# A change to a kernel

A Trainium2 kernel in Tile. Each change is traced through the code before it is run; then its result is given, and at the end why.

## The inputs

From the reference program:

~~~python
D_MODEL = 1024
BATCH = 1
SEQ = 512
DEPTH = 2
CHUNK = 64
N_A = max(1, DEPTH // 2)
N_B = DEPTH - N_A
GDN_HEADS = 8
GDN_HEAD_DIM = 128
GDN_WIDTH = GDN_HEADS * GDN_HEAD_DIM
CONV_WIDTH = 4
SB_HEADS = 16
SB_HEAD_DIM = 64
SB_WIDTH = SB_HEADS * SB_HEAD_DIM
Q_BLOCK = 128
EPS = 1e-6
DEPTH_2 = 1
ATT_HEADS = 16
ATT_KV_HEADS = 2
ATT_HEAD_DIM = 64
WINDOW = 128
ROPE_DIM = ATT_HEAD_DIM // 4
ROPE_THETA = 500000.0
ML_HEADS = 8
ML_QK_DIM = 64
ML_V_DIM = 128
ML_CHUNK = 64
GATE_CAP = 15.0
PEER_HEADS = 8
PEER_KEY_DIM = 128
N_KEYS = 128
N_EXPERTS = N_KEYS * N_KEYS
PEER_TOPK = 16
PEER_TOKEN_BLOCK = 128
ATT_Q_W = ATT_HEADS * ATT_HEAD_DIM
ATT_KV_W = ATT_KV_HEADS * ATT_HEAD_DIM
ML_QK_W = ML_HEADS * ML_QK_DIM
ML_V_W = ML_HEADS * ML_V_DIM
IN_SPLITS = (ATT_Q_W, ATT_KV_W, ATT_KV_W, ML_QK_W, ML_QK_W, ML_V_W, ML_HEADS, ML_HEADS, ML_V_W, D_MODEL, D_MODEL)
IN_WIDTH = ATT_Q_W + 2 * ATT_KV_W + 2 * ML_QK_W + 2 * ML_V_W + 2 * ML_HEADS + 2 * D_MODEL
def setup_inputs(seed=0):
    out = dict(first_inputs(seed))
    for name, value in second_inputs(seed + 1).items():
        if name != "x":
            out[name + "_2"] = value
    return out
def setup_inputs(seed=0):
    import zlib
    import numpy as np
    out = dict(_drawn_inputs(seed))
    spreads = {}
    factors = {'norm_g': 3.134,
     'o_gain_a': 4.105,
     'kv_norm_g': 5.047,
     'b_ada_kv': 3.674,
     'k_gain': 8.0,
     'q_gain_b': 8.0,
     'ml_i_bias_2': 64.0,
     'q_norm_gain_2': 37.782,
     'k_norm_gain_2': 33.661,
     'attn_sinks_2': 64.0,
     'ml_out_norm_gain_2': 30.4,
     'norm1_gain_2': 2.878,
     'norm2_gain_2': 8.0}
    for name, (base, spread) in spreads.items():
        noise = np.random.default_rng([zlib.crc32(name.encode()), seed]).standard_normal(out[name].shape)
        drawn = base * np.exp(spread * noise) if base else spread * noise
        out[name] = __import__('jax').numpy.asarray(drawn.astype(out[name].dtype))
    for name, factor in factors.items():
        out[name] = (out[name] * factor).astype(out[name].dtype)
    return out
~~~

## The kernel

This version passes the check below. Parts that the changes do not touch are left out, as marked.

~~~python
# ... lines 1 to 5 stand in the diff
from concourse import mybir
from concourse._compat import with_exitstack
F32 = mybir.dt.float32
F32R = mybir.dt.float32r
I32 = mybir.dt.int32
U32 = mybir.dt.uint32
BF16 = mybir.dt.bfloat16
AF = mybir.ActivationFunctionType
ALU = mybir.AluOpType
AX = mybir.AxisListType
P = 128
T = 512
D = 1024
KC = D // P
NT = T // P
# ... lines 21 to 25 left out
class Net:
    def __init__(self, ctx, tc, a, dump=None):
        self.ctx, self.tc, self.nc, self.a = ctx, tc, tc.nc, a
        self._dump = dump
        self.const = ctx.enter_context(tc.tile_pool(name="const", bufs=1))
        self.xp = ctx.enter_context(tc.tile_pool(name="xp", bufs=1))
        self.psst = ExitStack()
        self.ps = self.psst.enter_context(tc.tile_pool(name="ps", bufs=2, space=bass.MemoryType.PSUM))
        self.uid = 0
        self.rms, self.spare = None, []
        self.wstack = ExitStack()
        ctx.callback(self.wstack.close)
        self.ring(2, 3, 2)
    def dump(self, name, ap):
        if self._dump and name in self._dump:
            self.nc.sync.dma_start(self._dump[name], ap)
    def ring(self, blocks, raw, split, part=KC):
# ... lines 43 to 46 left out
        self.ws = self.wstack.enter_context(self.tc.tile_pool(name=f"ws{self.uid}", bufs=split, side="right"))
    def pj(self):
        if self.spare:
            tag = self.spare.pop(0)
            if tag != "pj":
                return self.pg(tag)
        self.uid += 1
        return self.ps.tile([P, 512], F32, tag="pj", name=f"pj{self.uid}")
    def psum(self, stack, **bufs):
        self.uid += 1
        self.pp = stack.enter_context(self.tc.tile_pool(name=f"pp{self.uid}", bufs=1, space=bass.MemoryType.PSUM))
        self.pbufs = bufs
        self.tag = next(iter(bufs))
    def pg(self, tag=None):
        self.uid += 1
        tag = tag or self.tag
        return self.pp.tile([P, 512], F32, tag=tag, name=f"{tag}{self.uid}", bufs=self.pbufs[tag])
# ... lines 64 to 75 left out
    def split(self, h, l, src, ea=None, eb=None):
        nc = self.nc
        if ea is None:
            nc.scalar.activation(h, src, AF.Copy)
        else:
            ea.tensor_copy(h, src)
        return (eb or nc.vector).tensor_tensor(l, src, h.bitcast(F32), op=ALU.subtract)
    def mm3(self, out, lh, ll, rh, rl, start, stop):
        mm = self.nc.tensor.matmul
        mm(out, lh, rh, start=start, stop=False)
        mm(out, lh, rl, start=False, stop=False)
        mm(out, ll, rh, start=False, stop=stop)
    def colsum(self, out, sq, n, first=True, last=True):
        for i in range(NT):
            self.nc.tensor.matmul(out[:, i:i + 1], sq[:, i * P:(i + 1) * P], self.ones[:, :1], start=first and i == 0,
                                  stop=last, skip_group_check=True)
    def rsqrt(self, pool, src, shape, scale, name, bufs=None):
        nc = self.nc
        n = math.prod(shape)
        v = pool.tile([P, n], F32, tag=f"rv{n}", name=f"rv_{name}", **({} if bufs is None else {"bufs": bufs}))
        nc.vector.tensor_scalar(v, src, scale, EPS, op0=ALU.mult, op1=ALU.add)
        nc.gpsimd.tensor_tensor(v, v, self.mhalf[:, :n], op=ALU.pow)
        return v
    def rows_of(self, cols, psum=None):
        p = self.pg(psum)
        for i in range(NT):
            self.nc.tensor.transpose(p[:, i * P:(i + 1) * P], cols[:, i:i + 1].to_broadcast([P, P]), self.ident)
        return p
# ... lines 104 to 109 left out
        self.ident, self.ones, sel = self.load_const(const, ("id", "one", "sel"))
# ... lines 111 to 123 left out
        t = tp.tile([P, D], F32, tag="ada", name="c_tanh")
        nc.scalar.activation(t, c, AF.Tanh, scale=0.5)
# ... lines 126 to 128 left out
    def ada(self, pool, w, j, bias, out, off=False):
        nc = self.nc
        self.uid += 1
        raw = pool.tile([P, D], F32, tag="ada", name=f"ada{self.uid}")
        nc.sync.dma_start(raw, w[j])
        if not off:
            return lambda: nc.vector.tensor_tensor_reduce(raw, raw, self.c_rep, 1.0, bias, ALU.mult, ALU.add, out)
        def two():
            nc.gpsimd.tensor_tensor(raw, raw, self.c_rep, op=ALU.mult)
            nc.scalar.activation(raw, raw, AF.Copy, accum_out=out)
            nc.vector.tensor_tensor(out, out, bias, op=ALU.add)
        return two
    def rstd(self, pool, xT, name, psum=None):
        nc = self.nc
        v, self.rms = self.rms, None
        if v is None:
            sums = [None, None]
            for k in range(KC):
                sq = pool.tile([P, T], F32, tag="sq", name=f"sq_{name}{k}", bufs=KC if name == "l0" else 3)
                sums[k % 2] = self.square(xT[:, k], sq, sums[k % 2], nc.gpsimd if k % 2 else nc.vector)
            v = self.mean(sums, name)
        return self.rows_of(v, psum)
    def square(self, x, sq, before, eng):
        self.nc.scalar.activation(sq, x, AF.Square)
        if before is not None:
            eng.tensor_tensor(sq, sq, before, op=ALU.add)
        return sq
    def mean(self, sq, name):
        p = self.pj()
        for n, s in enumerate(sq):
            self.colsum(p, s, 1, n == 0, n == len(sq) - 1)
        return self.rsqrt(self.const, p[:, :NT], [NT], 1.0 / D, name)
    def modnorm(self, pool, xT, r, scale, shift, H, L, name, tag="n", bufs=None):
        for k in range(KC):
            self.modnorm_block(pool, xT, r, scale, shift, H, L, name, k, tag, bufs)
    def modnorm_block(self, pool, xT, r, scale, shift, H, L, name, k, tag="n", bufs=None):
        nc = self.nc
        n = pool.tile([P, T], F32, tag=tag, name=f"n_{name}{k}", **({} if bufs is None else {"bufs": bufs}))
        if shift is None:
            nc.vector.scalar_tensor_tensor(n, xT[:, k], scale[:, k:k + 1], r, op0=ALU.mult, op1=ALU.mult)
        else:
# ... lines 170 to 175 stand in the diff
        raws = []
        for j in range(n):
            raw = self.wr.tile([P, KC, P], F32, tag="raw", name=f"wr{self.uid}_{j}")
            nc.sync.dma_start(raw[:, ks], w[j0 + j][:, ks])
            raws.append(raw)
        parts = {}
        def at(k):
            f = k // self.part
            if f not in parts:
                fs = slice(max(f * self.part, ks.start), min((f + 1) * self.part, ks.stop))
                wh = self.ws.tile([P, self.blocks, self.part, P], F32R, tag="wh", name=f"wh{self.uid}")
                wl = self.ws.tile([P, self.blocks, self.part, P], F32R, tag="wl", name=f"wl{self.uid}")
                o = slice(fs.start - f * self.part, fs.stop - f * self.part)
                for j, raw in enumerate(raws):
                    self.split(wh[:, j, o], wl[:, j, o], raw[:, fs], eb=nc.gpsimd if self.uid % 9 else nc.vector)
                parts[f] = wh, wl
            wh, wl = parts[f]
# ... lines 193 to 198 stand in the diff
            at = self.wtile(w, j0 + g, n, ks)
            if self.part == KC:
                for k in range(ks.start, ks.stop):
                    at(k)
            for j in range(n):
                p = self.pj()
# ... lines 205 to 211 stand in the diff
            n = min(2, nblk - g)
            at = self.wtile(w, j0 + g, n)
            for i2 in range(0, NT, 2):
                p = self.pj()[:, :2 * n * P].rearrange("p (i c) -> p i c", i=2)
                for i in range(2):
                    tt = slice((i2 + i) * P, (i2 + i + 1) * P)
                    for k in range(KC):
                        self.mm3(p[:, i].rearrange("p (j c) -> p j c", j=n), H[:, k, tt], L[:, k, tt], *at(k), k == 0, k == KC - 1)
                cb(g, n, i2, p)
    def proj_small(self, w16, act, cb):
        H, L = act
        p = self.pg()
        for i in range(NT):
            for k in range(KC):
                self.mm3(p[:, i * 16:(i + 1) * 16], H[:, k, i * P:(i + 1) * P], L[:, k, i * P:(i + 1) * P],
# ... lines 227 to 232 stand in the diff
            src = x_in(j) if first else held.pop(j)
            out = x_out[:, j] if last else src
            if gate is None:
                nc.vector.tensor_tensor(out, src, p, op=ALU.add)
            else:
                nc.vector.scalar_tensor_tensor(out, p, gate[:, j:j + 1], src, op0=ALU.mult, op1=ALU.add)
            held[j] = out
# ... lines 240 to 246 stand in the diff
def _layout_cols(widths):
    o = 0
    for name, w in widths:
        COLS[name] = (o, w)
        o += w
    return o
_layout_cols([("norm_g", 16), ("b_ada", 48), ("kv_norm_g", 8), ("b_ada_kv", 16),
              ("conv_w", 96), ("o_gain", 1), ("k_gain", 1), ("q_gain", 1),
              ("norm1", 8), ("qn", 64), ("kn", 64), ("ml_gain", 8), ("norm2", 8),
              ("alog", 1), ("dtb", 1), ("mib", 1), ("mfb", 1), ("sink", 16), ("invf", 8)])
# ... lines 257 to 267 stand in the diff
        H_, DH = 8, 128
        self.mods = self.const.tile([P, 64], F32, name="mods")
        m = lambda o, n=8: self.mods[:, o:o + n]
# ... lines 271 to 277 stand in the diff
            ac = st.enter_context(tc.tile_pool(name="g_adac", bufs=1))
            hH = hp.tile([P, KC, T], F32R, tag="hH", name="hH")
            hL = hp.tile([P, KC, T], F32R, tag="hL", name="hL")
            act = (hH, hL)
            w = a["w_in_a"]
            rts = ExitStack()
            rt = rts.enter_context(tc.tile_pool(name="g_rt", bufs=1))
            with tc.tile_pool(name="g_t", bufs=2) as tmp, tc.tile_pool(name="g_ada0", bufs=self.A0) as ap0:
                xT = self.xtile("x0")
                self.ada_setup(ac, ap)
# ... lines 288 to 297 stand in the diff
                    if k % 2 == 0:
                        for cb, (p, raw) in first.items():
                            nc.sync.dma_start(raw[:, k:k + 2], w[cb][:, k:k + 2])
                        if k == 0:
                            nc.sync.dma_start(w16[0], a["w16_a"])
                            self.split(w16[1], w16[2], w16[0])
                    for j in (8 + k, k):
                        self.ada(ap0, a["w_ada"][0], j, self.col("b_ada", j, 1), self.mod0[:, j:j + 1], j in self.OFF)()
                    nc.vector.scalar_tensor_tensor(sc[:, k:k + 1], self.mod0[:, 8 + k:9 + k], 1.0, self.col("norm_g", k, 1),
                                                   op0=ALU.add, op1=ALU.mult)
                    self.modnorm_block(tmp, xT, r, sc, self.mod0[:, :8], hH, hL, "l0", k)
                    for cb, (p, raw) in first.items():
                        if k % 2 == 0:
                            parts[cb] = [tmp.tile([P, 2, P], F32R, tag=f"w0{s}", name=f"w0{s}{cb}_{k}", bufs=self.WB) for s in "hl"]
                            self.split(*parts[cb], raw[:, k:k + 2], eb=nc.gpsimd)
                        wh, wl = parts[cb]
# ... lines 314 to 320 stand in the diff
            pb, pa = pba[0:8], pba[32:40]
            G, beta, beg, kd, t1, t2, rm = (rt.tile([8, T], F32, name=f"r_{n}") for n in ("G", "beta", "beg", "kd", "t1", "t2", "rm"))
            dtb = self.col("dtb")[:8]
            nea = rw.tile([8, 1], F32, name="nea")
            nc.scalar.activation(nea, self.col("alog")[:8], AF.Exp)
            nc.scalar.activation(t1, pa, AF.Abs, bias=dtb)
            nc.scalar.activation(t1, t1, AF.Exp, scale=-1.0)
            nc.scalar.activation(t1, t1, AF.Ln, bias=1.0)
            nc.vector.tensor_scalar(t2, pa, dtb, 0.0, op0=ALU.add, op1=ALU.max)
# ... lines 330 to 336 left out
            nc.vector.tensor_tensor(kd.rearrange("p (n c) -> p n c", c=64), Gc[:, :, 63:64].to_broadcast([8, 8, 64]), Gc,
                                    op=ALU.subtract)
            nc.scalar.activation(kd, kd, AF.Exp)
            nc.scalar.activation(beta, pb, AF.Tanh, scale=0.5)
            nc.vector.tensor_scalar(beta, beta, 0.5, 0.5, op0=ALU.mult, op1=ALU.add)
            nc.vector.tensor_tensor(beg, beta, t2, op=ALU.mult)
            pc = self.pg("n")
            for q, rr in enumerate((G, beta, beg, kd)):
                for i in range(NT):
                    nc.tensor.transpose(pc[:, (q * NT + i) * 8:(q * NT + i + 1) * 8], rr[:, i * P:(i + 1) * P], self.ident[:8, :8])
            gcol = rw.tile([P, 4, NT, 8], F32, name="gcol")
            nc.vector.tensor_copy(gcol, pc[:, :4 * NT * 8].rearrange("p (q i h) -> p q i h", q=4, i=NT))
            rr = rw.tile([P, T], F32R, name="rr")
            nc.vector.memset(rr.bitcast(F32), 0.0)
            self.split(rr[0:8], rr[32:40], G)
            self.split(rr[64:72], rr[96:104], beta)
            rts.close()
            self.hs = st.enter_context(tc.tile_pool(name="g_hs", bufs=1))
            hd = st.enter_context(tc.tile_pool(name="g_hd", bufs=1))
# ... lines 356 to 361 left out
            def conv(cb, p):
                t = hd.tile([P, T], F32, tag="y", name=f"y{cb}", bufs=self.YB)
                cw = lambda j: cwh[:, j * 24 + cb:j * 24 + cb + 1]
                nc.scalar.activation(t, p, AF.Identity, scale=cw(3))
                for s in (1, 2, 3):
                    nc.vector.scalar_tensor_tensor(t[:, s:], p[:, :T - s], cw(3 - s), t[:, s:], op0=ALU.mult, op1=ALU.add)
                th = hd.tile([P, T], F32, tag="th", name=f"th{cb}", bufs=2)
                nc.scalar.activation(th, t, AF.Tanh)
                nc.vector.scalar_tensor_tensor(t, th, 1.0, t, op0=ALU.add, op1=ALU.mult)
                y[cb] = t
            def silu_z(cb, p):
                t = hd.tile([P, T], F32, tag="z", name=f"z{cb}", bufs=4)
                nc.scalar.activation(t, p, AF.Tanh, scale=0.5)
                nc.vector.scalar_tensor_tensor(t, t, 1.0, p, op0=ALU.add, op1=ALU.mult)
                y[24 + cb] = t
            late = [(w_, j0 + j, bias[:, j:j + 1], o[:, j:j + 1]) for w_, j0, n, bias, o in (
                (a["w_ada"][0], 16, 8, self.col("b_ada", 16, 8), self.mod0[:, 16:24]),
                (a["w_ada_kv"], 0, 16, self.col("b_ada_kv"), self.modk),
                (a["w_ada"][1], 0, 24, self.col("b_ada", 24, 24), self.mod1)) for j in range(n)]
            came = [self.ada(ap, *late.pop(0)) for _ in range(2)]
            owed = [0.0]
            def aside(ins):
                owed[0] += self.RATE
                if owed[0] < 1:
                    return
                owed[0] -= 1
                if came:
                    with tc.issue_after(ins.ins):
                        came.pop(0)()
# ... lines 391 to 430 stand in the diff
    def rep(self, j, rr):
# ... lines 432 to 445 stand in the diff
        sq = new("sq", [T], 2)
        pk = self.pg()
        for i in range(NT):
            nc.tensor.transpose(pk[:, i * P:(i + 1) * P], k[:, i * P:(i + 1) * P], self.ident)
        for i in range(NT):
            tt = slice(i * P, (i + 1) * P)
            nc.scalar.activation(sq[:, tt], pk[:, tt], AF.Square, accum_out=ss[:, i:i + 1])
        nc.vector.tensor_scalar(ss, ss, EPS, None, op0=ALU.add)
# ... lines 454 to 480 stand in the diff
                tt = slice((i2 + i) * P, (i2 + i + 1) * P)
                for j, x in enumerate((kb, q)):
# ... lines 483 to 511 stand in the diff
            if lv > 1:
                pW = self.pg()
                for i in range(NT):
                    nc.tensor.transpose(pW[:, i * P:(i + 1) * P], X[:, i], self.ident)
                XT = new(f"XT{v}", [NT, P])
                nc.scalar.copy(XT, v4(pW))
            pY = self.pg()
            for i in range(NT):
# ... lines 520 to 544 stand in the diff
            pr, qr = slice(b * 64, b * 64 + 64), slice(64 - b * 64, 128 - b * 64)
            R, pS = ps[:, b * 256:b * 256 + P], ps[:, b * 256 + P:b * 256 + 256]
            if S is not None:
# ... lines 548 to 553 stand in the diff
                if S is None:
                    nc.vector.tensor_copy(S2, pS)
# ... lines 556 to 563 stand in the diff
            nc.scalar.activation(u[:, i], o[:, i], AF.Square, accum_out=ss[:, i:i + 1])
        for _ in range(2):
            nc.vector.tensor_tensor(ss, ss, rq, op=ALU.mult)
# ... lines 567 to 572 stand in the diff
DH_SCALE = float(128 ** -0.5)
class Sb(Gdn):
    def headnorm(self, pool, name, gain, out, after=None, swap=None):
        nc = self.nc
        xs = {}
        def cb(g, n, i2, p):
            w = 2 * n
            x = pool.tile([P, T], F32, tag="nsq", name=f"nsq_{name}{g}_{i2}", bufs=3)[:, :w * 128]
            x = x.rearrange("p (i a b) -> p i a b", i=2, b=64)
            pv = p.rearrange("p i (a b) -> p i a b", b=64)
            nc.scalar.activation(x, pv, AF.Square)
            ss = pool.tile([P, 2, w], F32, tag=f"nss{w}", name=f"nss_{name}{g}_{i2}")
            nc.vector.tensor_reduce(ss, x, axis=AX.X, op=ALU.add)
            r = self.rsqrt(pool, ss.rearrange("p i a -> p (i a)"), [2 * w], 1.0 / 64, f"{name}{g}_{i2}")
            r = r.rearrange("p (i a) -> p i a", i=2).unsqueeze(3).to_broadcast([P, 2, w, 64])
            nc.vector.tensor_tensor(x, pv, r, op=ALU.mult)
            if after is not None:
                after(x, i2)
            xs[i2] = x
            if i2 < NT - 2:
                return
            for j in range(n):
                for which in (0, 1)[:1 if swap is None else 2]:
                    pT = self.pg(self.TT)
                    for t2 in range(0, NT, 2):
                        src = xs[t2][:, :, 2 * j:2 * j + 2]
                        if which:
                            sw = pool.tile([P, 2, 2, 64], F32, tag="nsw", name=f"nsw_{name}{g}_{t2}")
                            for e in range(2):
                                nc.gpsimd.tensor_copy(sw[:, :, e], src[:, :, 1 - e])
                            src = sw
                        for i in range(2):
                            t0 = (t2 + i) * P
                            nc.tensor.transpose(pT[:, t0:t0 + P], src[:, i].rearrange("p a b -> p (a b)"), self.ident)
                    nc.scalar.activation(swap if which else out(g + j), pT, AF.Copy, scale=gain)
        return cb
    def sb(self, x1):
        nc, tc, a = self.nc, self.tc, self.a
        with ExitStack() as st:
            self.ring(2, self.R1, *self.S1)
            self.psum(st, l=6)
            self.TT = "l"
            hp = st.enter_context(tc.tile_pool(name="s_h", bufs=1))
            kv = st.enter_context(tc.tile_pool(name="s_kv", bufs=1))
            wk = st.enter_context(tc.tile_pool(name="s_wk", bufs=2))
            big = lambda tag, name: hp.tile([P, KC, T], F32R, tag=tag, name=name)
            kH, kL, hH, hL = big("kH", "kH"), big("kL", "kL"), big("hH1", "hH1"), big("hL1", "hL1")
# ... lines 620 to 637 left out
            oH, oL = big("kH", "oH1"), big("kL", "oL1")
            z = {}
            def silu_z(j, p):
                t = z[j] = wk.tile([P, T], F32, tag="z1", name=f"z1_{j}", bufs=3)
                nc.vector.tensor_scalar(t, p, -80.0, None, op0=ALU.max)
                nc.scalar.activation(t, t, AF.Exp, scale=-1.0)
                nc.scalar.activation(t, t, AF.Ln, bias=1.0)
                nc.scalar.activation(t, t, AF.Exp, scale=-1.0)
                nc.vector.tensor_tensor(t, t, p, op=ALU.mult)
# ... lines 647 to 661 left out
    def sb_pair(self, wk, j, kT, qT, v, idr, sbm, nui, nones):
        nc = self.nc
        mm = nc.tensor.matmul
# ... lines 665 to 677 left out
        new = lambda tag, n, dt=F32, bufs=1: wk.tile([P, bank[n].shape[1]], dt, tag=tag, name=f"{tag}_{n}_{j}", bufs=bufs)
# ... lines 679 to 705 left out
class Second(Sb):
# ... lines 707 to 734 left out
    def rope(self, pool, cos, sin, gain, w):
        nc = self.nc
        def after(x, i2):
# ... lines 738 to 742 left out
            x1, x2 = x[:, :, :, 0:8], x[:, :, :, 8:16]
# ... lines 744 to 748 left out
    def window_pair(self, wk, j, qT, kTx, v, wmask, idr, aH, aL):
        nc = self.nc
        mm = nc.tensor.matmul
# ... lines 752 to 754 left out
        for t2 in range(0, NT, 2):
# ... lines 756 to 758 left out
            for e in range(2):
                L = self.pg("l").rearrange("p (i s) -> p i s", i=2)
# ... lines 761 to 802 left out
    def gate_rows(self, rows, rw, tmp, act):
# ... lines 804 to 822 left out
        nc.scalar.activation(t, t, AF.Exp, scale=-1.0)
# ... lines 824 to 842 left out
        bc = lambda ap: ap.unsqueeze(2).to_broadcast([8, 8, 64])
        nc.vector.tensor_tensor(ch(M), ch(M), bc(mp), op=ALU.max)
        wi, ws = row("wi"), row("ws")
        nc.vector.tensor_tensor(ch(wi), bc(mp), ch(M), op=ALU.subtract)
        nc.scalar.activation(wi, wi, AF.Exp)
        nc.vector.tensor_tensor(ch(ws), ch(av), bc(ml), op=ALU.subtract)
        nc.scalar.activation(ws, ws, AF.Exp)
        nc.vector.tensor_tensor(b, b, M, op=ALU.add)
        nc.scalar.activation(b, b, AF.Exp, scale=-2.0)
# ... lines 852 to 857 left out
        gcol = rw.tile([P, 3, NT, 8], F32, name="mcol")
        nc.vector.tensor_copy(gcol, pc[:, :3 * NT * 8].rearrange("p (q i h) -> p q i h", q=3, i=NT))
        rr = rw.tile([P, T], F32R, name="mrr")
# ... lines 861 to 867 left out
    def mlstm_pair(self, wk, j, qT, kT, mv, gcol, rr, selp, dcm, mo, hH, hL):
        nc = self.nc
        mm = nc.tensor.matmul
        v4 = lambda t: t.rearrange("p (i c) -> p i c", i=NT)
        new = lambda tag, shape, bufs=2: wk.tile([P] + shape, F32, tag=tag, name=f"{tag}_{j}", bufs=bufs)
# ... lines 873 to 884 left out
        kw = new("mkw", [NT, 2, 64])
# ... lines 886 to 903 left out
        at = lambda i, e: num[(2 * i + e) // 3][:, (2 * i + e) % 3]
# ... lines 905 to 948 left out
    def second(self, x):
        nc, tc, a = self.nc, self.tc, self.a
        w = a["w_in"]
        with ExitStack() as st:
            hp = st.enter_context(tc.tile_pool(name="c_h", bufs=1))
            ct = st.enter_context(tc.tile_pool(name="c_c", bufs=1))
            big = lambda tag, name, dt=F32R: hp.tile([P, KC, T], dt, tag=tag, name=name)
            hH, hL = big("hH2", "hH2"), big("hL2", "hL2")
# ... lines 957 to 960 left out
            rw = st.enter_context(tc.tile_pool(name="m_rw", bufs=1))
# ... lines 962 to 970 left out
            with ExitStack() as s1:
                self.TT = "t"
                self.psum(s1, l=3, x=1, t=1, pt=1)
                wk = s1.enter_context(tc.tile_pool(name="c_wk", bufs=2))
                c1 = s1.enter_context(tc.tile_pool(name="c_c1", bufs=1))
# ... lines 976 to 997 left out
                def gates(c0, out, todo, n):
                    def gate(j, p):
# ... lines 1000 to 1002 left out
                    if n:
                        j0 = todo[0]
# ... lines 1005 to 1007 left out
                for j2 in range(0, 8, 2):
# ... lines 1009 to 1012 left out
                    if j2 == 2:
                        gcol, rr, selp = self.gate_rows(mix, rw, c1, act)
# ... lines 1015 to 1017 left out
            with ExitStack() as s2:
# ... lines 1019 to 1021 left out
                wk = s2.enter_context(tc.tile_pool(name="m_wk", bufs=2))
# ... lines 1023 to 1033 left out
                    g[j] = gp.tile([P, T], F32, tag="gate", name=f"gate{j}")
# ... lines 1035 to 1058 left out
class Peer(Second):
    NH, K = 8, 16
# ... lines 1061 to 1066 left out
    def peer(self, x, out, dense, sparse):
        nc, tc, a = self.nc, self.tc, self.a
        NH, K = self.NH, self.K
# ... lines 1070 to 1072 left out
        with ExitStack() as st:
# ... lines 1074 to 1078 left out
            s1 = ExitStack()
# ... lines 1080 to 1090 left out
            qT = s1.enter_context(tc.tile_pool(name="p_q", bufs=1)).tile([P, NH, T], F32, name="pqT")
            with tc.tile_pool(name="p_t", bufs=2) as tmp:
# ... lines 1093 to 1105 left out
            wk = s1.enter_context(tc.tile_pool(name="p_wk", bufs=1))
# ... lines 1107 to 1109 left out
            def fill(share):
# ... lines 1111 to 1124 left out
            gate, d1, d2 = self.peer_pick(wk, i0, qT, keys, small)
# ... lines 1126 to 1133 left out
            G = []
            for i in dense:
                gate, d1, d2 = self.peer_pick(wk, i, qT, keys, small)
# ... lines 1137 to 1144 left out
            self.combine(st, x, dense, i0, G, out, wait)
# ... lines 1146 to 1153 left out
    def peer_pick(self, wk, i, qT, keys, small):
        nc = self.nc
        NH, K = self.NH, self.K
        new = lambda tag, shape, dt=F32, bufs=1: wk.tile([P] + shape, dt, tag=tag, name=f"{tag}_{i}", bufs=bufs)
        ts, ti = new("ts", [NH, 2, K], bufs=2), new("ti", [NH, 2, K], U32)
        for h4 in range(0, NH, 4):
            for p in range(2):
                pr = slice(p * 64, p * 64 + 64)
                ps = self.pg("s")
# ... lines 1163 to 1179 left out
        gate = new("gate", [NH, K], bufs=2)
# ... lines 1181 to 1183 left out
        nc.vector.tensor_reduce(sm, gate, axis=AX.X, op=ALU.add)
        nc.vector.reciprocal(sm, sm)
        nc.vector.tensor_tensor(gate, gate, sm.unsqueeze(2).to_broadcast([P, NH, K]), op=ALU.mult)
# ... lines 1187 to 1250 left out
        for _ in range(n):
# ... lines 1252 to 1272 left out
        return h, l, self.split(h, l, raw, eb=eb)
    def activations(self, j, N, eb):
        wh, wl, ins = self.table("down", j, eb)
        pa = self.pj()[:, :N]
        for k in range(KC):
            ks = slice(k * P, (k + 1) * P)
# ... lines 1279 to 1282 left out
    def combine(self, st, x, dense, i0, G, out, wait):
        nc, tc = self.nc, self.tc
        mm = nc.tensor.matmul
        JG, TG, ND = self.JG, self.TG, len(dense)
        N = ND * P
        wk = st.enter_context(tc.tile_pool(name="p_k", bufs=2))
        more = st.enter_context(tc.tile_pool(name="p_raw2", bufs=3, reuse_waits="tile"))
        banks = lambda name, bufs: st.enter_context(
            tc.tile_pool(name=name, bufs=bufs, space=bass.MemoryType.PSUM, reuse_waits="tile"))
# ... lines 1292 to 1302 left out
        done = 0
        rest = len(self.gs)
        v = lambda t: t.rearrange("p (z g t) -> p z g t", z=ND, t=TG)
        for j in range(P):
# ... lines 1307 to 1325 left out
            done = (j + 1) * rest // P
# ... lines 1327 to 1346 left out
    B = []
# ... lines 1348 to 1379 left out
    parts = [col(i["norm_g"]), col(i["b_ada"]), col(i["kv_norm_g"]), col(i["b_ada_kv"]),
             col(i["conv_w_a"][0]), col(i["o_gain_a"]), col(two(i["k_gain"])), col(two(i["q_gain_b"])),
             col(i["norm1_gain_2"]), row(i["q_norm_gain_2"]), row(i["k_norm_gain_2"]),
             col(i["ml_out_norm_gain_2"]), col(i["norm2_gain_2"]),
             short(i["a_log_a"]), short(i["dt_bias_a"]), short(i["ml_i_bias_2"]), short(i["ml_f_bias_2"]),
             row(i["attn_sinks_2"]), row(INV_FREQ)]
    return np.ascontiguousarray(np.concatenate(parts, axis=1))
# ... lines 1387 to 1399 left out
    A = {"consts": consts(), "cols": columns(i), "xT": np.ascontiguousarray(i["x"][0].T), "c": i["c"]}
# ... lines 1401 to 1404 left out
        A[n] = blocks(i[n][0])
# ... lines 1406 to 1409 left out
        A[n] = blocks(i[n + "_2"][0])
# ... lines 1411 to 1430 left out
~~~

## The check

Each version is built for the chip and then run in the instruction-level simulator with its race detector on. The run must end, and the outputs must be finite and agree with the reference within bounds. A version can fail by a data race, a semaphore race, a deadlock, NaN or inf, wrong values, a read of memory that it has not written, or a refusal by the build. The simulator fills memory that was never written with NaN and refuses most reads of bytes that still belong to an earlier tile. Tile gives a tile its slot at its first write; tiles of one tag take their slots in the order in which the code first writes them, while other ready work may be reordered; a deadlock over slots is found when the kernel is built.

## Change 1, to the kernel above

~~~diff
--- before.py
+++ after.py
@@ -1,5 +1,5 @@
 import math
-from contextlib import ExitStack
+from contextlib import ExitStack, contextmanager
 import numpy as np
 import concourse.bass as bass
 import concourse.tile as tile
@@ -170,6 +170,18 @@
             nc.vector.tensor_tensor(n, xT[:, k], r, op=ALU.mult)
             nc.scalar.activation(n, n, AF.Identity, scale=scale[:, k:k + 1], bias=shift[:, k:k + 1])
         self.split(H[:, k], L[:, k], n, eb=nc.gpsimd if k % 2 else nc.vector)
+    @contextmanager
+    def in_order(self):
+        tc, bb = self.tc, self.nc.cur_bb.bb
+        n = len(bb.instructions)
+        yield
+        last = None
+        for i in list(bb.instructions)[n:]:
+            if i.engine == mybir.EngineType.PE:
+                if last is not None:
+                    tc.add_manual_dep(i, last.name, mybir.DependencyInfo(
+                        mybir.DependencyClass.NoSync, mybir.DependencyReason.DATA), reason="in_order")
+                last = i
     def wtile(self, w, j0, n=2, ks=slice(0, KC)):
         nc = self.nc
         self.uid += 1
@@ -193,6 +205,9 @@
             return wh[:, :n, k % self.part], wl[:, :n, k % self.part]
         return at
     def proj_T(self, w, j0, nblk, act, cb, ks=slice(0, KC)):
+        for _ in self.proj_steps(w, j0, nblk, act, cb, ks):
+            pass
+    def proj_steps(self, w, j0, nblk, act, cb, ks=slice(0, KC)):
         H, L = act
         for g in range(0, nblk, self.blocks):
             n = min(self.blocks, nblk - g)
@@ -205,7 +220,9 @@
                 for k in range(ks.start, ks.stop):
                     wh, wl = at(k)
                     self.mm3(p, wh[:, j], wl[:, j], H[:, k], L[:, k], k == ks.start, k == ks.stop - 1)
-                cb(g + j, p)
+                    if k == ks.stop - 1:
+                        cb(g + j, p)
+                    yield
     def proj_tok(self, w, j0, nblk, act, cb):
         H, L = act
         for g in range(0, nblk, 2):
@@ -227,6 +244,9 @@
                          w16[0][:, k], w16[1][:, k], k == 0, k == KC - 1)
         cb(p[:, :NT * 16].rearrange("p (i c) -> p i c", i=NT))
     def residual(self, w, act, gate, x_in, x_out, scratch=None, parts=(slice(0, KC),)):
+        for _ in self.residual_steps(w, act, gate, x_in, x_out, scratch, parts):
+            pass
+    def residual_steps(self, w, act, gate, x_in, x_out, scratch=None, parts=(slice(0, KC),)):
         nc = self.nc
         held = {}
         def cb(j, p, first, last):
@@ -240,7 +260,7 @@
             if last:
                 held["sq"] = self.square(out, src if scratch is None else scratch(j), held.get("sq"), nc.vector)
         for ks in parts:
-            self.proj_T(w, 0, KC, act, lambda j, p: cb(j, p, ks is parts[0], ks is parts[-1]), ks=ks)
+            yield from self.proj_steps(w, 0, KC, act, lambda j, p, ks=ks: cb(j, p, ks is parts[0], ks is parts[-1]), ks=ks)
         self.uid += 1
         self.rms = self.mean([held["sq"]], f"x{self.uid}")
 COLS = {}
@@ -257,11 +277,12 @@
 class Gdn(Net):
     SPARE_SB, SPARE_2, SPARE_P = "pj pj l l", "pj pj l l", "pj pj s s"
     RAW, SB_, PART = 3, 3, 2
-    FIRST, OFF, A0, WB, SPARE_0, SQ = (0, 8, 16), (), 12, 6, "v0", 8
+    FIRST, OFF, A0, WB = (0, 8, 16, 1, 9), (), 10, 10
     SP = 5
     YB = 8
-    EARLY_A, EARLY_OUT = (slice(0, 7), slice(7, 8)), (slice(0, 6), slice(6, 8))
-    RATE, LV = 1.0, 100
+    EARLY_A, EARLY_OUT = (slice(0, 6), slice(6, 8)), (slice(0, 6), slice(6, 8))
+    RATE = 1.0
+    FILL, PREP = 2.0, 1.0
     S1, S2, S3, R1 = (3, 4), (6, 2), (3, 4), 3
     def gdn(self):
         nc, tc, a = self.nc, self.tc, self.a
@@ -271,7 +292,7 @@
         self.mod0, self.mod1, self.modk = m(0, 24), m(24, 24), m(48, 16)
         with ExitStack() as st:
             self.ring(1, self.RAW, self.SB_, self.PART)
-            self.psum(st, n=2, v0=1, v1=1, s0=1, s1=1)
+            self.psum(st, n=6)
             hp = st.enter_context(tc.tile_pool(name="g_h", bufs=1))
             rw = st.enter_context(tc.tile_pool(name="g_rows", bufs=1))
             ap = st.enter_context(tc.tile_pool(name="g_ada", bufs=2))
@@ -288,10 +309,10 @@
                 for k in range(KC):
                     (nc.sync if k % 2 else nc.scalar).dma_start(xT[:, k], a["xT"][k * P:(k + 1) * P, :])
                 first = {cb: (p, tmp.tile([P, KC, P], F32, name=f"w0_{cb}", bufs=1)) for cb, p in zip(
-                    self.FIRST, (self.pj(), self.pj(), self.pg("s0"), self.pg("v0"), self.pg("v1")))}
+                    self.FIRST, (self.pj(), self.pj(), self.pg("n"), self.pg("n"), self.pg("n")))}
                 w16 = [tmp.tile([P, KC, 40], dt, name=f"w16{n}", bufs=1) for n, dt in (("", F32), ("h", F32R), ("l", F32R))]
                 r = self.rstd(tmp, xT, "l0", psum="n")
-                pba = self.pg("s1")
+                pba = self.pg("n")
                 sc = rw.tile([P, KC], F32, name="sc0")
                 parts = {}
                 for k in range(KC):
@@ -314,7 +335,6 @@
                         self.mm3(p, wh[:, k % 2], wl[:, k % 2], hH[:, k], hL[:, k], k == 0, k == KC - 1)
                     self.mm3(pba[:40], w16[1][:, k], w16[2][:, k], hH[:, k], hL[:, k], k == 0, k == KC - 1)
                 first = {cb: p for cb, (p, _) in first.items()}
-            self.spare = self.SPARE_0.split()
             dcm, strm, *lvs, lv0t = self.load_const(rw, ("dcm", "str", "lv0", "lv1", "lv2", "lv3", "lv4", "lv5", "lv0t"))
             self.masks = dcm, strm, lvs, lv0t
             oT = self.xtile("oT")
@@ -391,40 +411,101 @@
                 if late:
                     came.append(self.ada(ap, *late.pop(0), True))
             self.aside = aside
-            def project(h):
-                for cb in range(h, 32, 8):
-                    done = (lambda j, p: conv(cb, p)) if cb < 24 else lambda j, p: silu_z(h, p)
+            def project(*cbs):
+                for cb in cbs:
+                    done = (lambda j, p, cb=cb: conv(cb, p)) if cb < 24 else lambda j, p, cb=cb: silu_z(cb - 24, p)
                     if cb in first:
                         done(0, first[cb])
                     else:
-                        self.proj_T(w, cb, 1, act, done)
-            project(0)
-            for h in range(H_):
-                self.gdn_head(hd, h, y.pop(h), y.pop(8 + h), y.pop(16 + h), y.pop(24 + h), gcol, rr, oT)
-                if h + 1 < H_:
-                    project(h + 1)
-            self.dump("oT", oT)
-            while late or came:
-                if came:
-                    came.pop(0)()
-                if late:
-                    came.append(self.ada(ap, *late.pop(0), len(late) % self.LV != 0))
-            oH = hp.tile([P, KC, T], F32R, tag="hH", name="oH")
-            oL = hp.tile([P, KC, T], F32R, tag="hL", name="oL")
-            for k in range(KC):
-                self.split(oH[:, k], oL[:, k], oT[:, k])
-            x1 = {}
+                        yield from self.proj_steps(w, cb, 1, act, done)
             def x_in(j):
                 t = hd.tile([P, T], F32, tag="y", name=f"xi{j}", bufs=self.YB) if j < self.YB else \
                     hd.tile([P, T], F32, tag="z", name=f"xi{j}", bufs=4)
                 nc.scalar.dma_start(t, a["xT"][j * P:(j + 1) * P, :])
                 return t
+            x1, heads, o_ = {}, {}, {}
             class Out:
                 def __getitem__(_, at):
                     if not x1:
                         x1[0] = self.xtile("x1")
                     return x1[0][at]
-            self.residual(a["w_out_a"], (oH, oL), self.mod0[:, 16:24], x_in, Out(), parts=self.EARLY_A)
+            def prep(h):
+                t = heads[h] = {}
+                return self.gdn_prep(hd, h, t, *(y.pop(n + h) for n in (0, 8, 16)), gcol, rr)
+            def split_o(*ks):
+                if not o_:
+                    o_["H"] = hp.tile([P, KC, T], F32R, tag="hH", name="oH")
+                    o_["L"] = hp.tile([P, KC, T], F32R, tag="hL", name="oL")
+                for k in ks:
+                    self.split(o_["H"][:, k], o_["L"][:, k], oT[:, k])
+            def tail(h):
+                yield from self.gdn_tail(h, heads.pop(h), y.pop(24 + h), oT)
+                if h + 2 >= H_:
+                    split_o(h)
+            def run(gen, n=10 ** 6):
+                for _ in range(n):
+                    if next(gen, self) is self:
+                        break
+            def weave(main, fill, n, skip=0):
+                main, owed, at = list(main), 0.0, 0
+                while main:
+                    for g in list(main):
+                        if next(g, self) is self:
+                            main.remove(g)
+                            continue
+                        at += 1
+                        if at > skip:
+                            owed += n
+                            run(fill, int(owed))
+                            owed -= int(owed)
+            def both(*gens):
+                gens = list(gens)
+                while gens:
+                    for g in list(gens):
+                        if next(g, self) is self:
+                            gens.remove(g)
+                        else:
+                            yield
+            with self.in_order():
+                run(project(0, 8, 16, 1, 9))
+                f = project(17, 24)
+                weave([prep(0)], f, 2)
+                run(f)
+                f = project(25)
+                weave([prep(1)], f, 1)
+                run(f)
+                tails = []
+                for h in range(0, H_, 2):
+                    last = h + 2 == H_
+                    if last:
+                        split_o(*range(h - 2))
+                        fill = self.residual_steps(a["w_out_a"], (o_["H"], o_["L"]), self.mod0[:, 16:24],
+                                                   x_in, Out(), parts=self.EARLY_A)
+                    else:
+                        fill = project(8 + h + 2, h + 2, 16 + h + 2, 8 + h + 3, h + 3, 16 + h + 3)
+                    weave([*tails, *(self.gdn_inverse(hd, h + e, heads[h + e]) for e in range(2))],
+                          fill, *((0.8, 12) if last else (self.FILL, 0)))
+                    rec = [self.gdn_recur(h + e, heads[h + e]) for e in range(2)]
+                    tails = [tail(h + e) for e in range(2)]
+                    if last:
+                        weave(rec, fill, 0.5)
+                        while late or came:
+                            if came:
+                                came.pop(0)()
+                            if late:
+                                came.append(self.ada(ap, *late.pop(0), True))
+                        for g in tails:
+                            run(g, 1)
+                        run(fill, 12)
+                        weave(tails, fill, 0)
+                        run(fill)
+                    else:
+                        run(fill)
+                        fill = both(prep(h + 2), prep(h + 3), project(24 + h + 2, 24 + h + 3))
+                        weave(rec, fill, self.PREP)
+                        run(fill)
+                        for g in tails:
+                            run(g, 1)
             x1 = x1[0]
             self.dump("x1", x1)
         return x1
@@ -432,14 +513,15 @@
         p = self.pg()
         self.nc.tensor.matmul(p, self.selr[:, j:j + 1].to_broadcast([P, P]), rr, start=True, stop=True)
         return p
-    def gdn_head(self, hd, h, q, k, v, z, gcol, rows, oT):
+    def gdn_tiles(self, hd, h):
+        new = lambda tag, shape, bufs=1: hd.tile([P] + shape, F32, tag=tag, name=f"{tag}{h}", bufs=bufs)
+        late = lambda tag, shape, bufs=1: self.hs.tile([P] + shape, F32, tag=tag, name=f"{tag}{h}", bufs=bufs)
+        return new, late, lambda t: t.rearrange("p (i c) -> p i c", i=NT)
+    def gdn_prep(self, hd, h, t, q, k, v, gcol, rows):
         nc = self.nc
         dcm, strm, lvs, lv0t = self.masks
         mm = nc.tensor.matmul
-        self.tag = "n"
-        new = lambda tag, shape, bufs=1: hd.tile([P] + shape, F32, tag=tag, name=f"{tag}{h}", bufs=bufs)
-        late = lambda tag, shape, bufs=1: self.hs.tile([P] + shape, F32, tag=tag, name=f"{tag}{h}", bufs=bufs)
-        v4 = lambda t: t.rearrange("p (i c) -> p i c", i=NT)
+        new, late, v4 = self.gdn_tiles(hd, h)
         cols = late("cols", [4, NT], 4)
         rk, bk, kwc, rq = (cols[:, n] for n in range(4))
         ss = new("kss", [NT], 2)
@@ -454,27 +536,42 @@
         nc.vector.reciprocal(rk, ss)
         nc.vector.tensor_tensor(cols[:, 1:3], gcol[:, 1:3, :, h], rk.unsqueeze(1).to_broadcast([P, 2, NT]), op=ALU.mult)
         nc.gpsimd.tensor_tensor(rk, ss, self.mhalf[:, :NT], op=ALU.pow)
-        kw, kd, vb = new("kw", [NT, P], 2), late("kd", [NT, P], 2), new("vb", [NT, P], 2)
-        for o, c in ((kw, kwc), (kd, gcol[:, 3, :, h])):
-            for i in range(NT):
-                nc.scalar.activation(o[:, i], pk[:, i * P:(i + 1) * P], AF.Copy, scale=c[:, i:i + 1])
-        kb = new("kb", [T])
-        nc.vector.tensor_tensor(kb, k, self.rows_of(bk), op=ALU.mult)
+        kw, kd, vb = new("kw", [NT, P], 2), late("kd", [NT, P], 4), new("vb", [NT, P], 2)
+        nc.vector.tensor_tensor(kw, v4(pk), kwc.unsqueeze(2).to_broadcast([P, NT, P]), op=ALU.mult)
+        for i in range(NT):
+            nc.scalar.activation(kd[:, i], pk[:, i * P:(i + 1) * P], AF.Copy, scale=gcol[:, 3, i, h:h + 1])
         sq = new("sq", [T], 2)
         nc.scalar.activation(sq, q, AF.Square)
+        yield
         p = self.pg()
-        self.colsum(p, sq, 1)
-        r = self.rsqrt(hd, p[:, :NT], [NT], 1.0, f"q{h}", bufs=2)
-        nc.vector.tensor_scalar(rq, r, DH_SCALE, None, op0=ALU.mult)
+        for i in range(NT):
+            nc.tensor.transpose(p[:, i * P:(i + 1) * P], v[:, i * P:(i + 1) * P], self.ident)
+        nc.vector.tensor_tensor(rk, rk, gcol[:, 1, :, h], op=ALU.mult)
+        nc.vector.tensor_tensor(vb, v4(p), rk.unsqueeze(2).to_broadcast([P, NT, P]), op=ALU.mult)
+        yield
         pG = self.rep(h, rows)
-        eg = new("eg", [T])
+        eg = new("eg", [T], 2)
         nc.scalar.activation(eg, pG, AF.Exp)
-        A, B = late("A", [NT, P], 3), new("B", [NT, P], 2)
+        A, B = late("A", [NT, P], 4), new("B", [NT, P], 2)
         for i in range(NT):
             nc.vector.scalar_tensor_tensor(A[:, i], pG[:, i * P:(i + 1) * P], gcol[:, 0, i, h:h + 1], dcm,
                                            op0=ALU.subtract, op1=ALU.add)
         nc.scalar.activation(A, A, AF.Exp)
         nc.gpsimd.tensor_tensor(B, A, strm.unsqueeze(1).to_broadcast([P, NT, P]), op=ALU.mult)
+        WQ = late("WQ", [NT, 2, 2, 64], 4)
+        c4 = lambda ap: ap.rearrange("p (i b c) -> p i b c", i=NT, b=2)
+        for b in range(2):
+            nc.gpsimd.tensor_tensor(WQ[:, :, b, 1 - b], c4(q)[:, :, b], c4(eg)[:, :, b], op=ALU.mult)
+        gl = late("gl", [8], 4)
+        nc.gpsimd.tensor_copy(gl, eg.rearrange("p (n c) -> p n c", c=64)[:, :, 63])
+        yield
+        p = self.pg()
+        self.colsum(p, sq, 1)
+        r = self.rsqrt(hd, p[:, :NT], [NT], 1.0, f"q{h}", bufs=2)
+        nc.vector.tensor_scalar(rq, r, DH_SCALE, None, op0=ALU.mult)
+        kb = new("kb", [T], 2)
+        nc.vector.tensor_tensor(kb, k, self.rows_of(bk), op=ALU.mult)
+        yield
         for i2 in range(0, NT, 2):
             p = self.pg().rearrange("p (i a c) -> p i a c", i=2, a=2)
             for i in range(2):
@@ -483,29 +580,29 @@
                     mm(p[:, i, j], k[:, tt], x[:, tt], start=True, stop=True)
             for a, x in enumerate((B, A)):
                 nc.vector.tensor_tensor(x[:, i2:i2 + 2], p[:, :, a], x[:, i2:i2 + 2], op=ALU.mult)
-        WQ = late("WQ", [NT, 2, 2, 64], 2)
-        c4 = lambda ap: ap.rearrange("p (i b c) -> p i b c", i=NT, b=2)
-        for b in range(2):
-            nc.gpsimd.tensor_tensor(WQ[:, :, b, 1 - b], c4(q)[:, :, b], c4(eg)[:, :, b], op=ALU.mult)
-        gl = late("gl", [8], 2)
-        nc.gpsimd.tensor_copy(gl, eg.rearrange("p (n c) -> p n c", c=64)[:, :, 63])
-        p = self.pg()
-        for i in range(NT):
-            nc.tensor.transpose(p[:, i * P:(i + 1) * P], v[:, i * P:(i + 1) * P], self.ident)
-        nc.vector.tensor_tensor(rk, rk, gcol[:, 1, :, h], op=ALU.mult)
-        nc.vector.tensor_tensor(vb, v4(p), rk.unsqueeze(2).to_broadcast([P, NT, P]), op=ALU.mult)
+            yield
         p = self.pg()
         for i in range(NT):
             nc.tensor.transpose(p[:, i * P:(i + 1) * P], B[:, i], self.ident)
         Ls = new("Ls", [NT, P], 2)
         nc.scalar.copy(Ls, v4(p))
-        self.tag = v = f"v{h % 2}"
+        v = f"v{h % 2}"
         bc = lambda ap: ap.unsqueeze(1).to_broadcast([P, NT, P])
         X, XT = new(f"X{v}", [NT, P], 2), new(f"XT{v}", [NT, P])
         nc.gpsimd.tensor_tensor(X, B, bc(lv0t), op=ALU.mult)
         nc.gpsimd.tensor_tensor(XT, Ls, bc(lvs[0]), op=ALU.mult)
         nc.vector.tensor_tensor(X, bc(self.ident), X, op=ALU.subtract)
         nc.vector.tensor_tensor(XT, bc(self.ident), XT, op=ALU.subtract)
+        t.update(A=A, X=X, XT=XT, Ls=Ls, vb=vb, kw=kw, kd=kd, WQ=WQ, gl=gl, rq=rq, c4=c4)
+        yield
+    def gdn_inverse(self, hd, h, t):
+        nc = self.nc
+        mm = nc.tensor.matmul
+        lvs = self.masks[2]
+        new, late, v4 = self.gdn_tiles(hd, h)
+        v = f"v{h % 2}"
+        bc = lambda ap: ap.unsqueeze(1).to_broadcast([P, NT, P])
+        X, XT, Ls, WQ = t["X"], t["XT"], t["Ls"], t["WQ"]
         for lv in range(1, 6):
             Lm = new(f"Lm{v}", [NT, P])
             nc.gpsimd.tensor_tensor(Lm, Ls, bc(lvs[lv]), op=ALU.mult)
@@ -520,25 +617,33 @@
                 mm(pY[:, i * P:(i + 1) * P], Lm[:, i], X[:, i], start=True, stop=True)
             Y = new(f"Y{v}", [NT, P])
             nc.scalar.copy(Y, v4(pY))
+            yield
             pZ = self.pg()
             for i in range(NT):
                 mm(pZ[:, i * P:(i + 1) * P], XT[:, i], Y[:, i], start=True, stop=True)
             X2 = new(f"X{v}", [NT, P], 2)
             self.aside(nc.vector.tensor_tensor(X2, X, v4(pZ), op=ALU.subtract))
             X = X2
-        u = late("u", [NT, P], 2)
+            yield
         p = self.pg()
         for i in range(NT):
-            mm(p[:, i * P:(i + 1) * P], X[:, i], vb[:, i], start=True, stop=True)
-        nc.scalar.copy(u, v4(p))
+            mm(p[:, i * P:(i + 1) * P], t["kw"][:, i], X[:, i], start=True, stop=True)
+        for b in range(2):
+            nc.scalar.copy(WQ[:, :, b, b], t["c4"](p)[:, :, b])
+        u = t["u"] = late("u", [NT, P], 2)
         p = self.pg()
         for i in range(NT):
-            mm(p[:, i * P:(i + 1) * P], kw[:, i], X[:, i], start=True, stop=True)
-        for b in range(2):
-            nc.scalar.copy(WQ[:, :, b, b], c4(p)[:, :, b])
-        o = late("ot", [NT, P], 2)
+            mm(p[:, i * P:(i + 1) * P], X[:, i], t["vb"][:, i], start=True, stop=True)
+        nc.scalar.copy(u, v4(p))
+        o = t["o"] = late("ot", [NT, P], 2)
         nc.gpsimd.memset(o[:64, 0], 0.0)
-        ps = self.pg(f"s{h % 2}")
+        yield
+    def gdn_recur(self, h, t):
+        nc = self.nc
+        mm = nc.tensor.matmul
+        late = self.gdn_tiles(None, h)[1]
+        WQ, kd, gl, u, o = (t[n] for n in ("WQ", "kd", "gl", "u", "o"))
+        ps = t["ps"] = self.pg()
         S = None
         for c in range(T // 64):
             i, b = divmod(c, 2)
@@ -548,6 +653,7 @@
                 mm(R, WQ[:, i, b].rearrange("p a c -> p (a c)"), S, start=True, stop=True, skip_group_check=True)
                 nc.vector.tensor_tensor(u[pr, i], u[pr, i], R[pr], op=ALU.subtract)
                 nc.scalar.copy(o[pr, i], R[qr])
+                yield
             if c < T // 64 - 1:
                 mm(pS, kd[pr, i], u[pr, i], start=True, stop=True, skip_group_check=True)
                 S2 = late(f"S{h % 2}", [P], 2)
@@ -556,8 +662,13 @@
                 else:
                     nc.vector.scalar_tensor_tensor(S2, S, gl[:, c:c + 1], pS, op0=ALU.mult, op1=ALU.add)
                 S = S2
+                yield
+    def gdn_tail(self, h, t, z, oT):
+        nc = self.nc
+        _, late, v4 = self.gdn_tiles(None, h)
+        A, u, o, ps, rq = (t[n] for n in ("A", "u", "o", "ps", "rq"))
         for i in range(NT):
-            mm(ps[:, i * P:(i + 1) * P], A[:, i], u[:, i], start=True, stop=True, skip_group_check=True)
+            nc.tensor.matmul(ps[:, i * P:(i + 1) * P], A[:, i], u[:, i], start=True, stop=True, skip_group_check=True)
         nc.vector.tensor_tensor(o, o, v4(ps), op=ALU.add)
         ss = late("ss", [NT], 2)
         for i in range(NT):
@@ -567,6 +678,9 @@
         r = self.rsqrt(self.hs, ss, [NT], 1.0 / 128, f"o{h}", bufs=2)
         nc.vector.tensor_tensor(r, r, rq, op=ALU.mult)
         nc.gpsimd.tensor_tensor(o, o, r.unsqueeze(2).to_broadcast([P, NT, P]), op=ALU.mult)
+        yield
+        for _ in range(2):
+            yield
         for i in range(NT):
             nc.tensor.transpose(ps[:, i * P:(i + 1) * P], o[:, i], self.ident)
         self.aside(nc.vector.scalar_tensor_tensor(oT[:, h], ps, self.ogh, z, op0=ALU.mult, op1=ALU.mult))
~~~

### Trace

1. Hunks in order.
- Import of `contextmanager`.
- `in_order`: adds NoSync edges between consecutive PE instructions.
- `proj_T` and `residual` become generators, `proj_steps` and `residual_steps`, with `ks=ks` bound in the lambda.
- Constants: `FIRST` is now (0, 8, 16, 1, 9), `A0` 12 to 10, `WB` 6 to 10, `EARLY_A` now (0..6), (6..8).
- PSUM in `gdn`: one tag `n` with 6 banks, beside `pj` with 2.
- `first` and `pba` take `n` banks, and `SPARE_0` goes.
- The head loop becomes `project`, `prep`, `split_o`, `tail`, `run`, `weave` and `both`.
- `gdn_head` splits into `gdn_prep`, `gdn_inverse`, `gdn_recur` and `gdn_tail`. `kd`, `A`, `WQ` and `gl` go to 4 slots, `eg` and `kb` to 2.

2. PSUM at the start. `n=6` plus `pj` with 2 makes 8 banks, all of PSUM. `first` makes two `pj` tiles, but `self.mean` inside `rstd` writes its own `pj` tile first. A slot is given at first write, so that tile takes one, is read by `rsqrt`, and is freed before the two accumulators of blocks 0 and 8 are written. Tag `n` then holds `r`, three accumulators and `pba`: 5 of 6. This closes.

3. PSUM in the loop. Can the long-lived `ps = t["ps"] = self.pg()` tiles use up tag `n`? Two are held from `gdn_recur` to the end of `gdn_tail`. The other `pg` tiles (`pk`, `pG`, `pY`, `pZ` and so on) are written and read between two yields. At any point of program order that is two `ps` plus one or two transients, and in the prep step with `colsum` and `rows_of` plus the two `ps`, four. Six suffice, and every release depends on earlier code. The next pair of `ps` tiles is made after `weave([*tails, ...])` has run the tails out.

4. Inputs of `prep`. `prep(h)` is a plain function, so its `y.pop(n + h)` runs at the call. `prep(0)` needs y 0, 8, 16, which `run(project(0, 8, 16, 1, 9))` makes. `prep(1)` needs 1, 9, 17, and 17 is made by `f = project(17, 24)`, drained by `run(f)` beforehand. For h=0 the fill `project(10, 2, 18, 11, 3, 19)` is drained by `run(fill)` before `both(prep(2), prep(3), ...)` is built. Tag `y` has 8 slots and at most 6 live tiles until the last round. The z blocks 24 and 25 exist before the first tails, 26 and 27 come in the first `both`, so at most 4 `z` tiles are live. This closes.

5. Slots of the head tiles. While `prep(h+2)` and `prep(h+3)` run, heads h and h+1 still need `A`, `kd`, `WQ`, `gl` and `cols`, so four of each are wanted and four are given. `u` has 2 slots: the tail's last use is the Square into `u[:, i]` before its first yield, and the next `u` comes at the end of the next inverse. `ot` has 2: the tail transposes it after three further resumes, while each inverse takes ten yields before making a new one. `kw`, `vb`, `Ls` and the X tags are finished by the inverse before the next prep. Closed.

6. `WQ` and `gl`. `WQ[:, :, b, 1 - b]` is written in prep and `WQ[:, :, b, b]` at the end of the inverse. The recurrence reads both halves after that. `t["c4"](p)` gets the same rearrangement as before. `kw` is now one VectorE product of PSUM `pk` and an SBUF broadcast, a single PSUM input, which the Trainium skill's PSUM page allows.

7. `in_order`. Its edges run along program order for PE only. The matmuls have their operands produced earlier in that same order, so no cycle appears from the printed lines. The direction convention of `add_manual_dep` is the builder's, and nothing printed contradicts its use here.

8. `oH` and `oL`: who writes all 8 blocks? They are created by `split_o`, which writes only the blocks listed in `ks`. The removed code had `for k in range(KC)` over all of 0..7. The new calls are two:
- in the loop, `split_o(*range(h - 2))` when `last` is true. `last = h + 2 == H_` with `H_` = 8 means h=6, so `range(4)`: blocks 0, 1, 2, 3;
- in `tail(h)`, `if h + 2 >= H_: split_o(h)`.
For the tail: head 4 gives 6 >= 8, false; head 5 gives 7 >= 8, false; head 6 gives 8 >= 8, true; head 7 gives 9 >= 8, true. So the tails write blocks 6 and 7.
The union is {0, 1, 2, 3, 6, 7}. Are blocks 4 and 5 written elsewhere? The hunk continues from `weave` to `x1 = x1[0]` without omission, and no other line writes `o_["H"]` or `o_["L"]`. They are not.

9. Could `h` in `tail` be the loop's `h`? No: `def tail(h)` has its own parameter, bound at `tails = [tail(h + e) for e in range(2)]`. At loop h=4 that makes `tail(4)` and `tail(5)`, whose first step runs at the end of that round and whose rest runs in the h=6 `weave`. Both write `oT[:, 4]` and `oT[:, 5]`, but skip the split.

10. Are blocks 4 and 5 read? The fill at h=6 is `residual_steps(..., (o_["H"], o_["L"]), ..., parts=self.EARLY_A)` with first part `slice(0, 6)`. `proj_steps` runs `for k in range(ks.start, ks.stop)`, that is k = 0..5, and `self.mm3(p, wh[:, j], wl[:, j], H[:, k], L[:, k], ...)` reads `H[:, 4]` and `L[:, 4]` on the fifth step of output block 0, then block 5. It does so for every j in 0..7, and `run(fill)` guarantees the steps happen.

11. What do those bytes hold? `oH` has tag `hH` in `hp`, a pool with `bufs=1`, so it takes the slot of the earlier `hH`, whose blocks 4 and 5 were written by `modnorm_block`. The last reads of `hH` are in the projections of blocks 30 and 31, finished at h=4, so the slot does pass on. The new tile owns the slot from its first split; its blocks 4 and 5 still carry the normalised input of the previous tile. The simulator refuses such a read. No schedule changes this, since no writer exists.

12. Remaining places. `x_in` uses 8 `y` slots in the last round, when all earlier y tiles are consumed. The second part, `slice(6, 8)`, reads blocks 6 and 7; `run(fill, 12)` stays within the first part's 48 steps in total (8 blocks of 6), as far as the count shows: 0.8 a step after 12 and 0.5 a step in the recurrence. The inverse and tail weave has about 26 yields, giving about 11; the recurrence has about 30, giving 15; plus 12 makes about 38. The tails then finish with `n` = 0 before the rest runs. That order is sound. The added SBUF slots cannot be totalled because pool lines are left out.

13. Weighing. PSUM slots, y and z slots and head tiles close. The gap in step 8 is certain on every schedule: blocks 4 and 5 of `oH` and `oL` are read by the output projection without having been written under that tile. Were the stale bytes accepted, the values would be wrong instead, but the check refuses the read first. The forecast is a refused read of another tile's data.

Verdict before the run: it reads memory that it has not written, or goes out of bounds (chance of passing: 3 in 100).

### Result

The version read memory that it had not written, or went out of bounds.

~~~text
RuntimeError: Attempt to read data for sbuf tensor oH_4025 (id: 773) accessed memory that's potentially conflicting with
  - hH_106 (line 300, id: 13)
~~~

## Trying a fix

Steps 8 to 11 found this fault. In the message, `oH_4025` (id 773) is the tile being read; `hH_106` (line 300, id 13) is the earlier tile whose bytes blocks 4 and 5 still hold. The condition in `tail` must admit heads 4 and 5, whose rows exist only there.

~~~diff
--- before.py
+++ after.py
@@ -441,5 +441,5 @@
             def tail(h):
                 yield from self.gdn_tail(h, heads.pop(h), y.pop(24 + h), oT)
-                if h + 2 >= H_:
+                if h + 4 >= H_:
                     split_o(h)
             def run(gen, n=10 ** 6):
~~~

Blocks 0 to 3 come from the loop and 4 to 7 from the tails. In the last round, `tail(4)` and `tail(5)` end in the third pass of `weave`, before its thirteenth counted step starts `fill`, so both splits precede the reads. About 37 fill steps precede the last tails, below the 48 of the first part. The splits add no tile. A fault hidden behind this read, such as a race or wrong values, remains the main risk. Chance of passing: 87 in 100.

The patched version passed the check.

The pass confirms that blocks 4 and 5 have a writer before the projection reads them, and the check finds no second fault behind the first; the patched version was not run on a chip. The patch cures the fault and keeps the whole weave. One count before the run is off by one: the thirteenth counted step owes only 0.8, which `int(owed)` turns into 0, so `fill` first advances at the fourteenth. Both splits still come before it. Widening `split_o(*range(h - 2))` would not serve: `tail(4)` and `tail(5)` have not yet written `oT[:, 4]` and `oT[:, 5]` there.

## Why change 1 failed

A consumer such as this projection's matmuls may read only blocks that were written under its own tile; the simulator refuses most reads of bytes that still belong to an earlier tile in the same slot. The rule comes from the check. Before the change, `for k in range(KC)` wrote all eight blocks of `oH` and `oL` ahead of the projection.

By the code a chip would also be harmed: two of eight blocks would be multiplied from the old normalised input (not run).

The trace in hindsight. The forecast was right, by the real cause. Step 8 decided it, and steps 10 and 11 hold.

Step 12 miscounts: "the recurrence has about 30, giving 15" should be 28 yields (14 per head) giving 14, so "about 38" is 37; the bound of 48 still holds.

Step 7 left the direction of `add_manual_dep` to the builder, a guess. The pass of the patched version shows that its use here builds and runs in the simulator. It also bears out the PSUM, `y`, `z` and head-tile slots, and shows that the SBUF total, which step 12 could not form, fits.

To carry over. When one loop that fills every block of a tile is divided among several conditional calls, list the blocks each call writes and compare their union with the blocks the consumer reads, above all where the tile reuses an earlier tile's slot.
